# A change to a kernel

A Trainium2 kernel in raw Bass. Each change is traced through the code before it is run; then its result is given, and at the end why.

## The inputs

From the reference program:

~~~python
D_MODEL = 1024
BATCH = 1
SEQ = 512
DEPTH = 1
DEC_BATCH = 1
DEC_SEQ = 64
PAST_LEN = 512
CHUNK = 64
N_META = 16
HEAD_DIM = 64
A_HEADS = 4
B_HEADS = 8
A_WIDTH = A_HEADS * 2 * HEAD_DIM
B_WIDTH = B_HEADS * HEAD_DIM
MIX_WIDTH = A_WIDTH + B_WIDTH
QKV_WIDTH = 3 * MIX_WIDTH
ROT_DIM = HEAD_DIM // 4
ROPE_THETA = 500000.0
Q_BLOCK = 128
N_KEYS = 128
N_EXPERTS = N_KEYS * N_KEYS
PEER_HEADS = 8
PEER_TOPK = 16
D_KEY = 256
TOKEN_BLOCK = 256
EPS = 1e-6
NEG_BIG = -1e30
kernel_name = 'hybrid_diffattn_stickbreak_peer_stream'
_drawn_inputs = setup_inputs
def setup_inputs(seed: int = 0) -> dict:
    key = jax.random.key(seed)
    ks = jax.random.split(key, 19)
    nrm = lambda k, shape, scale=1.0: jax.random.normal(k, shape, jnp.float32) * scale
    t_cache = N_META + PAST_LEN
    return {
        'x_prompt': nrm(ks[0], (BATCH, SEQ, D_MODEL)),
        'x_sample': nrm(ks[1], (DEC_BATCH, DEC_SEQ, D_MODEL)),
        'cache_a_k': nrm(ks[2], (DEPTH, DEC_BATCH, t_cache, A_HEADS, 2 * HEAD_DIM)),
        'cache_a_v': nrm(ks[3], (DEPTH, DEC_BATCH, t_cache, A_HEADS, 2 * HEAD_DIM)),
        'cache_b_k': nrm(ks[4], (DEPTH, DEC_BATCH, t_cache, B_HEADS, HEAD_DIM)),
        'cache_b_v': nrm(ks[5], (DEPTH, DEC_BATCH, t_cache, B_HEADS, HEAD_DIM)),
        'meta_tokens': nrm(ks[6], (N_META, D_MODEL)),
        'g_attn': 1.0 + nrm(ks[7], (DEPTH, D_MODEL), 0.02),
        'w_qkv': nrm(ks[8], (DEPTH, D_MODEL, QKV_WIDTH), D_MODEL ** -0.5),
        'diff_lambda': nrm(ks[9], (DEPTH, 4, HEAD_DIM), 0.1),
        'a_norm_g': 1.0 + nrm(ks[10], (DEPTH, 2 * HEAD_DIM), 0.02),
        'b_norm_g': 1.0 + nrm(ks[11], (DEPTH, HEAD_DIM), 0.02),
        'w_o': nrm(ks[12], (DEPTH, MIX_WIDTH, D_MODEL), MIX_WIDTH ** -0.5),
        'g_ffn': 1.0 + nrm(ks[13], (DEPTH, D_MODEL), 0.02),
        'w_peer_q': nrm(ks[14], (DEPTH, D_MODEL, PEER_HEADS * D_KEY), D_MODEL ** -0.5),
        'peer_sub_keys': nrm(ks[15], (DEPTH, 2, N_KEYS, D_KEY // 2), (D_KEY // 2) ** -0.5),
        'peer_u': nrm(ks[16], (DEPTH, N_EXPERTS, D_MODEL), D_MODEL ** -0.5),
        'peer_v': nrm(ks[17], (DEPTH, N_EXPERTS, D_MODEL), PEER_HEADS ** -0.5),
        'g_final': 1.0 + nrm(ks[18], (D_MODEL,), 0.02),
    }
def setup_inputs(seed=0):
    import zlib
    import numpy as np
    out = dict(_drawn_inputs(seed))
    spreads = {}
    factors = {'diff_lambda': 3.393,
     'a_norm_g': 3.286,
     'b_norm_g': 3.03,
     'g_ffn': 8.462,
     'g_final': 8.307}
    for name, (base, spread) in spreads.items():
        noise = np.random.default_rng([zlib.crc32(name.encode()), seed]).standard_normal(out[name].shape)
        drawn = base * np.exp(spread * noise) if base else spread * noise
        out[name] = __import__('jax').numpy.asarray(drawn.astype(out[name].dtype))
    for name, factor in factors.items():
        out[name] = (out[name] * factor).astype(out[name].dtype)
    return out
~~~

## The kernel

This version passes the check below. Parts that the changes do not touch are left out, as marked.

~~~python
from contextlib import ExitStack
import numpy as np
import concourse.bass as bass
from concourse import mybir
F32 = mybir.dt.float32
F32R = mybir.dt.float32r
U32 = mybir.dt.uint32
ALU = mybir.AluOpType
ACT = mybir.ActivationFunctionType
AX_X = mybir.AxisListType.X
P = 128
D = 1024
KC = D // P
N_META, SEQ, DEC, PAST = 16, 512, 64, 512
HD = 64
AH, BH = 4, 8
KP = N_META + SEQ
T = KP + DEC
TQ = SEQ + DEC
HQ = TQ // 2
HT = T // 2
CHUNK = 64
EPS = 1e-6
LAM_INIT = 0.2
SCALE = HD ** -0.5
NEG = -1e30
LOWEST = -3.0e38
N_QKV, N_WO, N_PQ = 24, 8, 16
B_WO = N_QKV
B_PQ = B_WO + N_WO
# ... lines 31 to 37 stand in the diff
ND = 384
NG_A, NG_B = 128, 64
HEADS, TOPK = 8, 16
PAIRS = HEADS * TOPK
RT_A, RT_B, RT_D0, RT_D1, RT_D2 = 0, 1, 2, 3, 4
RT_TOK = [(ND, NG_A), (ND + NG_A, NG_B), (0, P), (P, P), (2 * P, P)]
RT_HEADS = [HEADS, HEADS // 2, HEADS, HEADS, HEADS]
EARLY = (RT_A, RT_D0, RT_D1)
N_CAND = 112
D2_EARLY = 6
# ... lines 48 to 95 left out
N_HEADS = AH + BH
# ... lines 97 to 99 left out
K_ROWS = [128, 128, 128, 128, 80]
# ... lines 101 to 109 left out
U_COLS = [336, 416, 400, 512]
LOG_BUFS = [2, 1, 1, 1]
# ... lines 112 to 117 left out
A_AT = 5
FIRST_BANK = [0, 2, 4]
NA = 4 * AH
# ... lines 121 to 125 left out
def mean_tile(c):
    return A_AT + 4 * c + 5
# ... lines 128 to 133 left out
def bass_hybrid_step(nc, x_t, consts, tables, gains, lam_p, cache_k, cache_v, cache_vt, w_tiles, sub_keys,
                     u_rows, v_rows, g_rows, y_out, kv_out):
# ... lines 136 to 138 left out
    with ExitStack() as ctx:
        base = [16512]
        def at(name, shape, dt, off):
            return nc.alloc_sbuf_tensor_at(name, shape, dt, offset=off)
# ... lines 143 to 167 left out
        region = base[0]
        assert region <= 229344 - 121472
        off = region
        qkv = at("qkv", [P, 24, T], F32, off)
# ... lines 172 to 180 left out
        k_cache = at("k_cache", [P, 8, T], F32, off)
        wo_hi = at("wo_hi", [P, KC, T], F32R, region)
# ... lines 183 to 189 left out
        ntmp = at("ntmp", [P, 2, T], F32, norm_off + 4 * T * 4)
        sq_sum = at("sq_sum", [P, T], F32, norm_off + 3 * T * 4)
        n1_off = region + 24 * T * 4
        nsq1 = at("nsq1", [P, 2, T], F32, n1_off)
        sq_sum1 = at("sq_sum1", [P, T], F32, n1_off + 2 * T * 4)
        nrs1 = at("nrs1", [P, 8], F32, n1_off + 3 * T * 4)
        off = m0_off
        log_hi, log_lo = [], []
        for u in range(4):
            for part, name in ((log_hi, "log_hi"), (log_lo, "log_lo")):
# ... lines 200 to 205 stand in the diff
        w_two = at("w_two", [P, HD], F32, xh_off + 10752 + 2 * T * 4)
        r_rot = at("r_rot", [HD, T], F32, xh_off + 10752 + 2 * T * 4 + 256)
        t_abs = [at(f"t_abs{k}", [P, 512], F32, xh_off + 2048 * k) for k in range(4)]
        prob = at("prob", [P, PROBS, 512], F32, xh_off + 10752)
        md_hi = at("md_hi", [P, KC, ND], F32R, region)
        md_lo = at("md_lo", [P, KC, ND], F32R, region + KC * ND * 4)
        ring_off = [region + 2 * KC * ND * 4 + 4096 * k for k in range(3)] + [m0_off + 4096 * k for k in range(4)]
        ring = [at(f"ring{k}", [P, D], F32, ring_off[k]) for k in range(RING_V)]
        raw_u = [raw[:, 0], raw[:, 1]] + [at(f"raw{k}", [P, KC, P], F32, m0_off + 8192 + 4096 * (k - 2))[:] for k in (2, 3)]
        mq_hi = at("mq_hi", [P, KC, TQ], F32R, m0_off)
# ... lines 216 to 218 left out
        sc_off = region + 36864
# ... lines 220 to 270 left out
        g_in = [at("g_in0", [P, N_GB, GL_TILES, GB_TOK], F32, sc_off),
                at("g_in1", [P, N_GB, GL_TILES, GB_TOK], F32, region)]
# ... lines 273 to 280 left out
        ps = ctx.enter_context(nc.psum_tensor("ps", [P, 8, 512], F32))
# ... lines 282 to 290 left out
        tables_in, caches_in, va_cache_in = sem("tables_in"), sem("caches_in"), sem("va_cache_in")
        rot_in, rot_back = sem("rot_in"), sem("rot_back")
# ... lines 293 to 299 left out
        nm_sq, nm_sum, nm_ln, nm_fac = sem("nm_sq"), sem("nm_sum"), sem("nm_ln"), sem("nm_fac")
        nm_x, nm_hi, nm_lo = sem("nm_x"), sem("nm_hi"), sem("nm_lo")
        factor1_ready = sem("factor1_ready")
        vt_done, vt_taken = sem("vt_done"), sem("vt_taken")
        rope_step, rope_done = sem("rope_step"), sem("rope_done")
        lam_in_s = sem("lam_in_s")
        samples_copied = sem("samples_copied")
# ... lines 307 to 311 left out
        a_step, a_w, a_t, a_wt, a_o, a_out = (sem("a_step"), sem("a_w"), sem("a_t"), sem("a_wt"), sem("a_o"),
                                              sem("a_out"))
        ak_stored, bkv_stored = sem("ak_stored"), sem("bkv_stored")
        av_stored = [sem(f"av_stored{h}") for h in range(AH)]
# ... lines 316 to 332 left out
        v_hi_ready, v_ready = sem("v_hi_ready"), sem("v_ready")
        act_in_s = [sem(f"act_in{k}") for k in range(3)]
        g_in_s = [sem("g_in0"), sem("g_in1")]
        b_sum, b_folded = sem("b_sum"), sem("b_folded")
        h_in, fin_step = sem("h_in"), sem("fin_step")
        y_sum, y_sq, y_std, y_rs, y_ready = sem("y_sum"), sem("y_sq"), sem("y_std"), sem("y_rs"), sem("y_ready")
        y_stored = sem("y_stored")
        block = ctx.enter_context(nc.Block())
        MULT, ADD, SUB = ALU.mult, ALU.add, ALU.subtract
        def merged(c):
# ... lines 343 to 348 stand in the diff
            return SAMPLED.index(w) + 1
        def a_rows(s):
            return [N_META, N_META + 2 * P, N_META + 3 * P, KP][s % 4], [2 * P, P, P, HD][s % 4]
        def groups_of(i, lag):
            g0 = G_PER * (i - G_AT - lag)
            return [g for g in range(g0, g0 + G_PER) if 0 <= g < N_GRP]
        ring_slots, last_use, landings = [], [None] * RING_V, [0] * RING_V
        for op in range(N_OPS):
            k = op % RING_U if op < RING_AT else (op - RING_AT) % RING_V
            landings[k] += 1
# ... lines 359 to 373 left out
        def _(sp):
# ... lines 375 to 379 left out
            def load_tile(n):
                sp.wait_ge(w_split, n + 1)
                w = QKV_TILES[n] if n < N_QKV else n
# ... lines 383 to 387 left out
            def move_out(p):
                w = QKV_TILES[p]
# ... lines 390 to 394 left out
                if w < 8:
                    h = w - 4
                    if h:
                        sp.wait_ge(rot_back, 64 * h)
                    for t, c in enumerate((h, 4 + h)):
                        for m in range(2):
                            o, r = 32 * t + 16 * m, HD * m
                            sp.dma_start(r_own[o:o + 16, :], qkv[r:r + 16, c, :]).then_inc(rot_in, 16)
                            sp.dma_start(r_rot[o:o + 8, :], qkv[r + 8:r + 16, c, :]).then_inc(rot_in, 16)
                            sp.dma_start(r_rot[o + 8:o + 16, :], qkv[r:r + 8, c, :]).then_inc(rot_in, 16)
                    sp.wait_ge(rope_done, h + 1)
                    for t, c in enumerate((h, 4 + h)):
                        for m in range(2):
                            o, r = 32 * t + 16 * m, HD * m
                            sp.dma_start(qkv[r:r + 16, c, :], r_own[o:o + 16, :]).then_inc(rot_back, 16)
                elif w < 12:
                    sp.dma_start(kv_out[1][:, w - 8, :], qkv[:, w, :]).then_inc(av_stored[w - 8], 16)
                else:
                    sp.dma_start(kv_out[w // 4 - 2][:, w % 4, :], qkv[:, w, :]).then_inc(bkv_stored, 16)
            for n in range(1, N_QKV + 2):
# ... lines 415 to 417 left out
            move_out(N_QKV - 2)
            move_out(N_QKV - 1)
            load_tile(N_QKV + 2)
# ... lines 421 to 426 left out
            for n in range(N_QKV + 3, B_U + 2):
# ... lines 428 to 438 left out
            def load_v(i):
                if i < 4:
                    sp.wait_ge(hot_used, N_GRP)
                elif i < V_SLOTS:
# ... lines 443 to 518 left out
        def _(pool):
            pool.wait_ge(x_in[KC - 1], 16)
            pool.dma_start(lam_in[:], lam_p.partition_broadcast(P)).then_inc(lam_in_s, 16)
            pool.dma_start(tab[:], tables).then_inc(tables_in, 16)
            pool.dma_start(k_cache[:, :, 0:KP], cache_k).then_inc(caches_in, 16)
            pool.dma_start(vs_t[:, :, 0:N_META], cache_vt).then_inc(caches_in, 16)
            pool.dma_start(vb_cache[:], cache_v[:, :, 512:1024]).then_inc(caches_in, 16)
            pool.wait_ge(norm_sems["n1"]["sq"], KC)
            pool.wait_ge(norm_sems["n1"]["lo"], KC)
            pool.dma_start(va_cache[:], cache_v[:, :, 0:512]).then_inc(va_cache_in, 16)
# ... lines 529 to 542 stand in the diff
            pool.dma_start(subk[:], sub_keys).then_inc(subk_in, 16)
            pool.wait_ge(norm_sems["n2"]["lo"], KC)
            pool.dma_start(g_bc[:], g_rows[0, :].partition_broadcast(P)).then_inc(bc_in, 16)
            for s, (table, blk, k) in enumerate(OPS):
                if s == 0:
                    pool.wait_ge(idx_ready, 1)
                if s == N_UA:
                    pool.wait_ge(idx_ready, 2)
                slot, _, before = ring_slots[s]
                if before is not None:
# ... lines 553 to 559 left out
        def _(pe):
# ... lines 561 to 593 left out
            def turn_values(n, c, tail):
                w = (8 if c < 4 else 16) + c
                pe.wait_ge(free_qkv, evicted(w))
                if c or tail:
                    pe.wait_ge(vt_taken, 2 * c + tail)
                if n > A_AT:
                    pe.wait_ge(nm_ln, 2 * len([j for j in range(AH) if mean_tile(j) < n + tail]))
                    pe.wait_ge(a_prob, a_maps(min(NA, n - A_AT)))
                if not tail:
                    for kt in range(4):
                        mm = nc.tensor.transpose(ps[:, 5, kt * P:(kt + 1) * P], qkv[:, w, kt * P:(kt + 1) * P], ident)
                else:
                    pe.wait_ge(caches_in, 48)
                    pe.wait_ge(samples_copied, samples_upto(w))
                    nc.tensor.transpose(ps[0:80, 5, 0:P], qkv[:, w, 512:T], ident)
                    mm = nc.tensor.transpose(ps[0:80, 5, P:2 * P], vs_t[:, c, :], ident)
                mm.then_inc(vt_done, 1)
            def a_scores(s):
# ... lines 612 to 616 left out
                pe.wait_ge(rot_back, 64 * h + 64)
                if kind == 2:
                    pe.wait_ge(vt_taken, 2 * len([n for n in V_COLS if n < A_AT + s]))
                if kind == 2 and h >= 1:
                    pe.wait_ge(nm_ln, 2 * h)
                if kind == 3:
                    pe.wait_ge(caches_in, 48)
                    pe.wait_ge(samples_copied, samples_upto(4 + h))
                for i, o, w in A_SUB[kind]:
                    for b0 in range(0, w, 512):
                        n = min(512, w - b0)
                        for m in range(2):
                            r = slice(HD * m, HD * m + HD)
                            if kind < 3:
                                dst = ps[:, 2 + 2 * m + b0 // 512, o:o + n]
                                q, k = qkv[r, h, N_META + P * i:N_META + P * (i + 1)], qkv[r, 4 + h, b0:b0 + n]
                            else:
                                dst = ps[r, 2 + b0 // 512, 0:n]
                                q, k = qkv[r, h, KP:T], k_cache[r, h, b0:b0 + n]
# ... lines 636 to 638 left out
            def a_turn(s):
                kind, main = s % 4, A_MAIN[s % 4]
                pe.wait_ge(a_w, s + 1)
                if s:
                    pe.wait_ge(a_wt, s)
                    pe.wait_ge(a_out, s)
                    pe.wait_ge(nm_ln, 2 * len([c for c in range(AH) if mean_tile(c) <= A_AT + s]))
# ... lines 646 to 661 left out
            def a_values(s):
# ... lines 663 to 665 left out
                pe.wait_ge(vt_taken, 2 * h + 2)
# ... lines 667 to 682 left out
            def means(c, bank, tail):
                pe.wait_ge(nm_sq, c + 1)
                for b, o, n in ((bank, 0, 512), (tail, 512, TQ - 512)):
                    if c < AH:
                        mm = nc.tensor.matmul(ps[:, b, 0:n], ones, qkv[:, c, o:o + n], start=True, stop=True)
                    else:
                        for r in (0, HD):
                            mm = nc.tensor.matmul(ps[r:r + HD, b, 0:n], ones[r:r + HD, 0:HD], qkv[r:r + HD, c, o:o + n],
                                                  start=True, stop=True)
                mm.then_inc(nm_sum, 1)
            def b_means(c, half):
                if half == 0:
                    pe.wait_ge(nm_sq, c + 1)
                else:
                    pe.wait_ge(nm_ln, 2 * c + 1)
                o = HQ * half
                for r in (0, HD):
                    mm = nc.tensor.matmul(ps[r:r + HD, 7, HD:HD + HQ], ones[r:r + HD, 0:HD], qkv[r:r + HD, c, o:o + HQ],
                                          start=True, stop=True)
                mm.then_inc(nm_sum, 1)
            def qk(h, kind, kt, dst, start):
                r, c = 64 * (h % 2), h // 2
                rows = K_ROWS[kt]
                if kind == "p":
                    k = qkv[r:r + 64, 16 + c, kt * P:kt * P + rows]
                    q = qkv[r:r + 64, 12 + c, N_META + Q_FROM[kt]:KP]
                else:
                    k = k_cache[r:r + 64, 4 + c, kt * P:kt * P + rows]
                    q = qkv[r:r + 64, 12 + c, KP:T]
                return nc.tensor.matmul(dst, k, q, start=start, stop=True, skip_group_check=True)
            def b_add(idx, lhs, rhs, rows, o, n):
                return nc.tensor.matmul(ps[0:rows, bank_of(idx), o:o + n], lhs, rhs, start=False, stop=True,
                                        skip_group_check=True)
            def b_logits(first):
                pair = (first, first + 1)
                for g, (kind, kt, o, n) in enumerate(GROUPS[b_at(first)[1]]):
                    for idx in pair:
                        qk(b_at(idx)[0], kind, kt, ps[0:K_ROWS[kt], bank_of(idx), o:o + n], g == 0)
                for idx in pair:
                    u = b_at(idx)[1]
                    if u == 0:
                        mm = b_add(idx, ident_r[0:80, 0:80], negm_r[0:80, 0:80], 80, 256, 80)
                    else:
                        for _, kt, o, n in GROUPS[u]:
                            nm, m0 = (P - 16, 16) if kt == 0 else (P, 0)
                            mm = b_add(idx, ident_r[:], negm_r[:, m0:m0 + nm], P, o, nm)
                    mm.then_inc(b_z, 1)
            def b_sums(idx):
# ... lines 731 to 739 stand in the diff
                            b_add(idx, ones_r[0:r2, :], rhs, P, 0, 64 * k2)
                        b_add(idx, tri_r[:], logs(lg, 0, P, 0, 256), P, 0, 256)
# ... lines 742 to 748 stand in the diff
                                b_add(idx, ones_r[0:r2, :], logs(lg, v, r2, at_k, n - c), P, o + c, n - c)
                            v, at_k = P_AT[kt]
                            mm = b_add(idx, tri_r[:], logs(lg, v, P, at_k, n), P, o, n)
                mm.then_inc(b_cum, 1)
            def b_values(first):
                pair = (first, first + 1)
                u = b_at(first)[1]
                pe.wait_ge(b_prob, first + 2)
                if first == 0:
                    pe.wait_ge(vt_taken, 16)
                    pe.wait_ge(a_out, NA)
                if u == 0 and first >= 8:
                    pe.wait_ge(b_out, first // 8)
                for g, (kind, kt, o, n) in enumerate(GROUPS[u]):
                    rows = K_ROWS[kt]
                    for idx in pair:
# ... lines 765 to 769 left out
                        else:
                            v = v_nat[0:rows, kt, vc:vc + 64]
                            dst, start = ps[r:r + 64, 6, Q_FROM[kt]:512], kt == 4
                        mm = nc.tensor.matmul(dst, v, prob[0:rows, idx % PROBS, o:o + n], start=start, stop=True,
                                              skip_group_check=True)
                        if g == len(GROUPS[u]) - 1:
                            mm.then_inc(b_av, 1)
            def projection(n):
                def ready(h):
                    if n >= 3:
                        pe.wait_ge(free_qkv, h + 1 if n == 3 else 2 * n + h - 1)
                    if n == N_QKV - 1:
                        pe.wait_ge(a_out, NA)
                def beside(i):
                    if n == 1 and i == 36:
                        stat("n1", sq_sum1, T, 7).then_inc(norm_sems["n1"]["sum"], 1)
                    if n == 2 and i == 23:
                        pe.wait_ge(norm_sems["n1"]["rs"], 2)
                        spread("n1", 6, T, 1, lambda b, m: nrs1[0:m, b:b + 1].broadcast_to((m, P)))
                    if i == 3 and 0 <= n - A_AT - 1 < NA:
                        a_turn(n - A_AT - 1)
                    if i == 10 and 0 <= n - A_AT < NA:
                        a_scores(n - A_AT)
                    if i in (16, 42) and n in V_COLS:
                        turn_values(n, V_COLS[n], i // 42)
                    if i == 28 and 0 <= n - A_AT - 1 < NA:
                        a_values(n - A_AT - 1)
                    for c in range(AH):
                        if i == 22 and n == mean_tile(c):
# ... lines 799 to 816 stand in the diff
                     chunk=split_of("n1") if n == 0 else None, beside=beside)
            pe.wait_ge(consts_in, 32)
            for n in range(N_QKV):
                projection(n)
            for j in range(2, N_BP + B_LAG + 1):
                for c in range(AH, KC - 2):
                    if j == 4 * (c - AH) + 9:
                        b_means(c, 0)
                if j < N_BP:
                    if j == 3:
                        pe.wait_ge(free_qkv, 2 * N_QKV)
                        pe.wait_ge(samples_copied, len(SAMPLED))
                    if j >= 3:
                        pe.wait_ge(b_prob, 2 * j - 4)
                        b_logits(2 * j)
                for c in range(AH, KC - 2):
                    if j == 4 * (c - AH) + 10:
# ... lines 834 to 853 left out
            pe.wait_ge(nm_ln, 2 * KC - 2)
# ... lines 855 to 976 left out
        def _(act):
            def hi_part(n, slot, k):
                act.wait_ge(raw_in[slot], k * 16)
                act.wait_ge(half_done, n * 2 + 2)
                nc.scalar.copy(w_hi[:, slot], raw[:, slot]).then_inc(hi_ready, 1)
            nc.scalar.preload_act_table_set("sqrt_and_others")
            act.wait_ge(consts_in, 32)
            n1 = norm_sems["n1"]
            for c in range(KC):
                act.wait_ge(x_in[c], 16)
                nc.scalar.mul(m0_hi[:, c, :], xh[:, c, :], gn[:, G_ATTN + c:G_ATTN + c + 1]).then_inc(n1["hi"], 1)
                if c == 1:
                    hi_part(0, 0, 1)
            for c in range(KC):
                if c >= 2:
                    act.wait_ge(n1["added"], c - 1)
# ... lines 993 to 998 stand in the diff
                                     scale=1.0 / D).then_inc(n1["std"], 1)
            nc.scalar.preload_act_table_set("natural_log_exp_and_others")
            def take_values(c, tail):
                act.wait_ge(vt_done, 2 * c + tail + 1)
                if not tail:
                    dst, src = v_nat[:, 0:4, P * c:P * c + P], ps[:, 5, 0:512]
                else:
                    dst, src = v_nat[0:80, 4:6, P * c:P * c + P], ps[0:80, 5, 0:2 * P]
                nc.scalar.copy(dst, src.rearrange("p (k c) -> p k c", c=P)).then_inc(vt_taken, 1)
# ... lines 1008 to 1033 left out
            def a_given(s):
# ... lines 1035 to 1037 left out
                nc.scalar.copy(qkv[:, 8 + s // 4, q0:q0 + n], ps[:, 7, 256:256 + n]).then_inc(a_out, 1)
            def nm_square(c):
                if c < AH:
                    act.wait_ge(a_out, 4 * c + 4)
                else:
                    act.wait_ge(b_out, c - AH + 1)
                    act.wait_ge(ak_stored, 16 * AH)
                nc.scalar.square(qkv[:, c, 0:TQ], merged(c)).then_inc(nm_sq, 1)
            def nm_log(c, src, o, n):
                nc.scalar.activation(qkv[:, c, o:o + n], src, ACT.Ln, bias=eps,
                                     scale=1.0 / (P if c < AH else HD)).then_inc(nm_ln, 1)
            def nm_logs(c, bank, tail):
                act.wait_ge(nm_sum, c + 1 if c < AH else c + 3)
# ... lines 1051 to 1055 left out
            def nm_factor(c):
                act.wait_ge(nm_ln, 2 * c + 2)
                nc.scalar.activation(qkv[:, c, 0:TQ], qkv[:, c, 0:TQ], ACT.Exp, scale=-0.5).then_inc(nm_fac, 1)
# ... lines 1059 to 1061 left out
            def b_units(j):
                pair = (2 * j, 2 * j + 1)
                units = UNITS[j % 4]
                for idx in pair:
                    act.wait_ge(b_z, idx + 1)
                    if idx >= 4:
                        act.wait_ge(b_lo, idx - 3)
                    for rows, o, n in units:
                        e = nc.scalar.activation(t_abs[idx % 4][0:rows, o:o + n], ps[0:rows, bank_of(idx), o:o + n], ACT.Abs)
                    e.then_inc(b_abs, 1)
                for idx in pair:
                    act.wait_ge(b_abs, idx + 1)
                    for rows, o, n in units:
                        t = t_abs[idx % 4][0:rows, o:o + n]
                        e = nc.scalar.activation(t, t, ACT.Exp, scale=-1.0)
                    e.then_inc(b_exp, 1)
                for idx in pair:
                    act.wait_ge(b_exp, idx + 1)
                    for rows, o, n in units:
                        t = t_abs[idx % 4][0:rows, o:o + n]
# ... lines 1082 to 1088 stand in the diff
                    nc.scalar.copy(ident_r[:], ident)
                    nc.scalar.copy(negm_r[:], negm).then_inc(b_consts, 1)
                if n == 3:
                    act.wait_ge(lam_step, 2)
                    nc.scalar.activation(lam[:, 2:4], lam[:, 0:2], ACT.Exp).then_inc(lam_exp, 1)
                s = n - A_AT
                if 0 <= s - 1 < NA:
                    a_turned(s - 1)
                if n in V_COLS:
# ... lines 1098 to 1103 stand in the diff
                        nm_factor(c)
                    if n == mean_tile(c) + 1:
                        nm_high(c)
                if 0 <= s - 1 < NA:
                    a_given(s - 1)
                for c in range(AH):
                    if n == mean_tile(c) - 1:
# ... lines 1111 to 1118 stand in the diff
                        act.wait_ge(b_cum, idx + 1)
                        if idx >= PROBS:
                            act.wait_ge(b_av, idx - PROBS + 1)
                        for rows, o, n in UNITS[b_at(idx)[1]]:
                            e = nc.scalar.activation(prob[0:rows, idx % PROBS, o:o + n], ps[0:rows, bank_of(idx), o:o + n],
                                                     ACT.Exp)
                        e.then_inc(b_prob, 1)
                if j == N_BP + 1:
                    nm_logs(KC - 2, 4, 5)
                for c in range(AH, KC - 2):
# ... lines 1129 to 1136 stand in the diff
                    b_units(j)
# ... lines 1138 to 1143 stand in the diff
            nm_square(KC - 1)
            nm_high(KC - 2)
            nm_logs(KC - 1, 4, 5)
            nm_factor(KC - 1)
            nm_high(KC - 1)
            def residual_highs(c):
                x = xh[:, c, N_META:T]
                nc.scalar.mul(mq_hi[:, c], x, gn[:, G_FFN + c:G_FFN + c + 1]).then_inc(mq_hi_done, 1)
                if c >= 2:
                    act.wait_ge(norm_sems["n2"]["added"], c - 1)
                nc.scalar.square(nsq[:, c % 2, 0:TQ], x).then_inc(norm_sems["n2"]["sq"], 1)
            for u in range(N_WO):
                if u >= 1:
                    hi_part(B_WO + u + 1, (u + 1) % 2, (B_WO + u + 1) // 2 + 1)
# ... lines 1158 to 1169 left out
            for u in range(N_PQ):
                n = B_PQ + u
                hi_part(n + 1, (u + 1) % 2, (n + 1) // 2 + 1)
# ... lines 1173 to 1287 left out
        def _(dve):
            TT, TS = nc.vector.tensor_tensor, nc.vector.tensor_scalar
            def lo_part(n, slot, src=None):
                dve.wait_ge(hi_ready, n + 1)
                TT(w_lo[:, slot], raw[:, slot] if src is None else src, w_hi[:, slot].bitcast(F32), SUB).then_inc(w_split, 1)
# ... lines 1293 to 1299 left out
            def lambdas():
                dve.wait_ge(lam_in_s, 16)
                lp = lam_in[:].rearrange("p (a b d) -> p a b d", a=2, b=2)
                TT(lp[:, :, 0, :], lp[:, :, 0, :], lp[:, :, 1, :], MULT).then_inc(lam_step, 1)
                dve.wait_ge(lam_step, 1)
                nc.vector.tensor_reduce(lam[:, 0:2], lp[:, :, 0, :], AX_X, ADD).then_inc(lam_step, 1)
                dve.wait_ge(lam_exp, 1)
                TT(lam[:, 4:5], lam[:, 3:4], lam[:, 2:3], SUB).then_inc(lam_step, 1)
                dve.wait_ge(lam_step, 3)
                TS(lam[:, 5:6], lam[:, 4:5], -LAM_INIT, None, ADD).then_inc(lam_step, 1)
                TS(gn[:, G_A:G_A + 1], gn[:, G_A:G_A + 1], 1.0 - LAM_INIT, None, MULT).then_inc(lam_step, 1)
                dve.wait_ge(lam_step, 5)
                nc.vector.memset(lam[0:HD, 6:7], 1.0)
                nc.vector.tensor_copy(lam[HD:P, 6:7], lam[HD:P, 5:6]).then_inc(lam_step, 1)
                dve.wait_ge(lam_step, 6)
            dve.wait_ge(consts_in, 32)
            n1 = norm_sems["n1"]
            for c in range(KC):
                dve.wait_ge(n1["hi"], c + 1)
                nc.vector.scalar_tensor_tensor(m0_lo[:, c, :], xh[:, c, :], gn[:, G_ATTN + c:G_ATTN + c + 1],
                                               m0_hi[:, c, :].bitcast(F32), MULT, SUB).then_inc(n1["lo"], 1)
                if c == 1:
                    lo_part(0, 0)
            for c in range(1, KC):
# ... lines 1324 to 1333 stand in the diff
            k_step = 0
            def a_step_done(ins):
                nonlocal k_step
                ins.then_inc(a_step, 1)
                k_step += 1
                dve.wait_ge(a_step, k_step)
            def a_greatest(s):
                dve.wait_ge(a_s, 2 * s + 2)
                if s % 4 == 3:
                    nc.vector.tensor_reduce(stat[:, 0:1], psf[:, 1024:1024 + T], AX_X, ALU.max, negate=True).then_inc(a_neg, 1)
                    return
                for _, o, w in A_SUB[s % 4]:
                    e0 = o + w
                    if w > 512:
                        nc.vector.memset(ps_maps[0:CHUNK, :, e0 - CHUNK:512], NEG)
                        last = nc.vector.memset(ps_maps[0:CHUNK, :, 512:e0], NEG)
                    else:
                        last = nc.vector.memset(ps_maps[0:CHUNK, :, e0 - CHUNK:e0], NEG)
                a_step_done(last)
                for t, (_, o, w) in enumerate(A_SUB[s % 4]):
                    last = nc.vector.tensor_reduce(stat[:, 2 * t:2 * t + 2], ps_maps[:, :, o:o + w], AX_X, ALU.max, negate=True)
                last.then_inc(a_neg, 1)
            def a_combine(s):
                kind = s % 4
                n, subs = A_MAPS[kind], A_SUB[kind]
                dve.wait_ge(a_prob, a_maps(s + 1))
                a_step_done(nc.vector.reciprocal(stat[:, 8:8 + n], stat[:, 4:4 + n]))
                if kind == 3:
                    TS(w_two[:], two, stat[:, 8:9], lam[:, 6:7], MULT, MULT).then_inc(a_w, 1)
                    return
                for t, (_, o, w) in enumerate(subs):
                    TS(stat[:, 12 + t:13 + t], stat[:, 9 + 2 * t:10 + 2 * t], lam[:, 5:6], None, MULT)
                    last = TS(p_a[:, 0, o:o + w], p_a[:, 0, o:o + w], stat[:, 8 + 2 * t:9 + 2 * t], None, MULT)
                a_step_done(last)
                for t, (_, o, w) in enumerate(subs):
                    last = nc.vector.scalar_tensor_tensor(p_a[:, 0, o:o + w], p_a[:, 1, o:o + w], stat[:, 12 + t:13 + t],
                                                          p_a[:, 0, o:o + w], MULT, ADD)
                last.then_inc(a_w, 1)
            def nm_scaled(c):
                dve.wait_ge(nm_fac, c + 1)
                nc.vector.scalar_tensor_tensor(merged(c), merged(c), gn[:, G_A:G_A + 1] if c < AH else gn[:, G_B:G_B + 1],
                                               qkv[:, c, 0:TQ], MULT, MULT).then_inc(nm_x, 1)
            def nm_low(c):
                dve.wait_ge(nm_hi, c + 1)
                TT(wo_lo[:, c, 0:TQ], merged(c), wo_hi[:, c, 0:TQ].bitcast(F32), SUB).then_inc(nm_lo, 1)
            def take_half(u, h):
                dve.wait_ge(half_done, 2 * u + h + 5)
                dst, src = qkv[:, QKV_TILES[u], h * HT:(h + 1) * HT], ps[:, proj_bank(u) + h, 0:HT]
                f = factor1[:, h * HT:(h + 1) * HT]
                if QKV_TILES[u] // 4 in (0, 3):
                    nc.vector.scalar_tensor_tensor(dst, src, SCALE, f, MULT, MULT).then_inc(free_qkv, 1)
                else:
                    TT(dst, src, f, MULT).then_inc(free_qkv, 1)
            def rope(h):
                dve.wait_ge(rot_in, 192 * h + 192)
                TT(r_own[:], r_own[:], tab[:, 0, :], MULT).then_inc(rope_step, 1)
# ... lines 1390 to 1419 stand in the diff
                    t = t_abs[idx % 4][0:rows, o:o + n]
                    last = nc.vector.scalar_tensor_tensor(t, ps[0:rows, bank_of(idx), o:o + n], 0.0, t, ALU.max, ADD)
                last.then_inc(b_soft, 1)
# ... lines 1423 to 1429 stand in the diff
                if c >= LOG_BUFS[u]:
                    dve.wait_ge(b_cum, 8 * (c + 1 - LOG_BUFS[u]))
                for rows, o, n in UNITS[u]:
                    t, hi, _ = log_parts(idx, rows, o, n)
                    last = nc.vector.tensor_copy(hi, t)
                last.then_inc(b_hi, 1)
            def log_low(idx):
                dve.wait_ge(b_hi, idx + 1)
                for rows, o, n in UNITS[b_at(idx)[1]]:
                    t, hi, lo = log_parts(idx, rows, o, n)
                    last = TT(lo, t, hi.bitcast(F32), SUB)
                last.then_inc(b_lo, 1)
            def b_taken(c):
                dve.wait_ge(b_av, 8 * c + 8)
                if c >= 1:
                    dve.wait_ge(nm_ln, 2 * min(AH + c, KC - 2))
                else:
# ... lines 1447 to 1452 stand in the diff
                if j == 3:
                    lo_part(B_WO + 1, 1)
                if j == 12:
                    nm_scaled(AH)
                if j == 14:
# ... lines 1458 to 1464 stand in the diff
            for c in (KC - 2, KC - 1):
                nm_scaled(c)
                nm_low(c)
            def route_low(c):
                dve.wait_ge(mq_hi_done, c + 1)
                nc.vector.scalar_tensor_tensor(mq_lo[:, c], xh[:, c, N_META:T], gn[:, G_FFN + c:G_FFN + c + 1],
                                               mq_hi[:, c].bitcast(F32), MULT, SUB).then_inc(mq_lo_done, 1)
            for u in range(N_WO):
                if u >= 1:
                    lo_part(B_WO + u + 1, (u + 1) % 2)
# ... lines 1475 to 1511 left out
            for u in range(N_PQ):
                lo_part(B_PQ + u + 1, (u + 1) % 2)
# ... lines 1514 to 1637 left out
            def gathered(s):
                table, blk, k = OPS[s]
                slot, n, _ = ring_slots[s]
                rows = ring[slot][:]
# ... lines 1642 to 1650 left out
                if table == "u":
                    nc.vector.tensor_tensor_reduce(rows, rows, x_n[:, blk], 1.0, 0.0, MULT, ADD,
# ... lines 1653 to 1657 left out
                if k < 2:
                    TS(dst, rows, by, None, MULT).then_inc(gath_used, 1)
                else:
                    dve.wait_ge(gath_used, s - 1)
                    nc.vector.scalar_tensor_tensor(dst, rows, by, dst, MULT, ADD).then_inc(gath_used, 1)
# ... lines 1663 to 1669 left out
            def product(i):
# ... lines 1671 to 1675 left out
                elif i % 4 == 0:
# ... lines 1677 to 1694 left out
            for i in range(N_EXP):
                for g in groups_of(i, 0):
                    one_hot(g)
                if i + 1 < N_EXP:
                    lo_part(B_U + i + 1, (i + 1) % 2, raw_u[(i + 1) % RAW_SLOTS])
# ... lines 1700 to 1786 left out
def kernel(x_prompt, x_sample, cache_a_k, cache_a_v, cache_b_k, cache_b_v, meta_tokens, g_attn, w_qkv,
# ... lines 1788 to 1796 left out
    def k_t(c):
        return np.asarray(c).reshape(KP, 4, P).transpose(2, 1, 0)
    cache_k = np.concatenate([k_t(cache_a_k[0, 0]), k_t(cache_b_k[0, 0])], axis=1)
    va, vb = np.asarray(cache_a_v)[0, 0].reshape(KP, 512), np.asarray(cache_b_v)[0, 0].reshape(KP, 512)
# ... lines 1801 to 1824 left out
    a_shape, b_shape = (1, 1, -1, AH, 2 * HD), (1, 1, -1, BH, HD)
    parts = [(a_k, a_shape), (a_v, a_shape), (b_k, b_shape), (b_v, b_shape)]
    return ((np.ascontiguousarray(y[None, :SEQ]), np.ascontiguousarray(y[None, SEQ:]))
            + tuple(np.ascontiguousarray(a[:KP].reshape(s)) for a, s in parts)
            + tuple(np.ascontiguousarray(a[KP:].reshape(s)) for a, s in parts))
~~~

## The check

Each version is built for the chip and then run in the instruction-level simulator with its race detector on. The run must end, and the outputs must be finite and agree with the reference within bounds. A version can fail by a data race, a semaphore race, a deadlock, NaN or inf, wrong values, a read of memory that it has not written, or a refusal by the build. The simulator fills memory that was never written with NaN and refuses most reads of bytes that still belong to an earlier tile.

## Change 1, to the kernel above

~~~diff
--- before.py
+++ after.py
@@ -31,7 +31,7 @@
 B_U = B_PQ + N_PQ
 N_EXP = 128
 QKV_TILES = [0, 4, 8, 1, 5, 9, 2, 6, 10, 3, 7, 11, 20, 21, 22, 23, 16, 12, 17, 13, 18, 14, 19, 15]
-SAMPLED = [w for w in QKV_TILES if w // 4 in (1, 2, 4, 5)]
+SAMPLED = [8, 4, 9, 5, 10, 6, 11, 7] + [w for w in QKV_TILES if w // 4 in (4, 5)]
 V_COLS = {4: 0, 8: 1, 12: 2, 16: 3, 17: 4, 18: 5, 20: 6, 21: 7}
 def evicted(w):
     return 2 * QKV_TILES.index(w) + 2
@@ -200,6 +200,7 @@
                 part.append(at(f"{name}{u}", [P, LOG_BUFS[u], 2, U_COLS[u]], F32R, off))
                 off += LOG_BUFS[u] * 2 * U_COLS[u] * 4
         assert off <= region
+        log_first = [at(f"log_first{k}", [P, 2, U_COLS[0]], F32R, region + 5 * T * 4 + 8 * U_COLS[0] * k) for k in range(2)]
         wt_a = at("wt_a", [P, 5, P], F32, xh_off)
         va_cache = at("va_cache", [P, 4, 512], F32, xh_off + 2560)
         p_a = at("p_a", [P, 2, T], F32, xh_off + 10752)
@@ -343,6 +344,10 @@
             return qkv[:, 8 + c if c < 4 else 16 + c, N_META:T]
         def proj_bank(n):
             return FIRST_BANK[n] if n < 3 else 6 if n == N_QKV - 1 else 0
+        def logs_of(part, u, h):
+            if u == 0 and h < 2:
+                return log_first[part]
+            return (log_hi, log_lo)[part][u][:, (h // 2) % LOG_BUFS[u]]
         def bank_of(idx):
             return (idx + 2) % 6
         def samples_upto(w):
@@ -529,14 +534,14 @@
             for w in QKV_TILES:
                 c = w % 4
                 pool.wait_ge(free_qkv, evicted(w))
-                if w // 4 == 1:
-                    pool.wait_ge(rot_back, 64 * c + 64)
-                    nc.gpsimd.tensor_copy(k_cache[:, c, KP:T], qkv[:, w, KP:T]).then_inc(samples_copied, 1)
-                    pool.dma_start(kv_out[0][:, c, :], qkv[:, w, :]).then_inc(ak_stored, 16)
-                elif w // 4 in (2, 5):
+                if w // 4 in (2, 5):
                     nc.gpsimd.tensor_copy(vs_t[:, c + w // 20 * 4, N_META:80], qkv[:, w, KP:T]).then_inc(samples_copied, 1)
                 elif w // 4 == 4:
                     nc.gpsimd.tensor_copy(k_cache[:, 4 + c, KP:T], qkv[:, w, KP:T]).then_inc(samples_copied, 1)
+                if w // 4 == 2:
+                    pool.wait_ge(rot_back, 64 * c + 64)
+                    nc.gpsimd.tensor_copy(k_cache[:, c, KP:T], qkv[:, 4 + c, KP:T]).then_inc(samples_copied, 1)
+                    pool.dma_start(kv_out[0][:, c, :], qkv[:, 4 + c, :]).then_inc(ak_stored, 16)
             pool.wait_ge(bkv_stored, 16 * 8)
             pool.wait_ge(ak_stored, 16 * 4)
             pool.wait_ge(half_done, 4 + 2 * B_PQ)
@@ -731,9 +736,9 @@
                 h, u = b_at(idx)
                 pe.wait_ge(b_lo, idx + 1)
                 def logs(lg, v, rows, o, n):
-                    return lg[v][0:rows, (h // 2) % LOG_BUFS[v], h % 2, o:o + n]
+                    return logs_of(lg, v, h)[0:rows, h % 2, o:o + n]
                 if u == 0:
-                    for lg in (log_hi, log_lo):
+                    for lg in range(2):
                         for k2 in range(4, 0, -1):
                             r2 = K_ROWS[k2]
                             rhs = logs(lg, 0, r2, S_AT[k2], 64).unsqueeze(1).broadcast_to((r2, k2, 64))
@@ -742,7 +747,7 @@
                         mm = b_add(idx, tri_r[0:80, 0:80], logs(lg, 0, 80, 256, 80), 80, 256, 80)
                 else:
                     for _, kt, o, n in GROUPS[u]:
-                        for lg in (log_hi, log_lo):
+                        for lg in range(2):
                             for k2 in range(4, kt, -1):
                                 c, r2 = Q_FROM[k2] - Q_FROM[kt], K_ROWS[k2]
                                 v, at_k = P_AT[k2]
@@ -799,18 +804,18 @@
                             pe.wait_ge(vt_taken, 2 * len([m for m in V_COLS if m <= n]) - (n in V_COLS))
                             pe.wait_ge(a_wt, min(NA, 4 * c + 5))
                             means(c, 5, 6)
-                    if i == 42 and n == N_QKV - 2:
+                    if i == 4 and n == N_QKV - 2:
                         pe.wait_ge(b_consts, 1)
                         pe.wait_ge(caches_in, 48)
                         pe.wait_ge(samples_copied, samples_upto(16))
                         pe.wait_ge(free_qkv, evicted(12))
                         pe.wait_ge(a_prob, a_maps(NA))
+                        b_logits(0)
+                    if i == 4 and n == N_QKV - 1:
+                        pe.wait_ge(vt_taken, 16)
                         pe.wait_ge(nm_ln, 2 * AH)
-                        pe.wait_ge(vt_taken, 16)
-                        b_logits(0)
-                    if i == 14 and n == N_QKV - 1:
                         b_logits(2)
-                    if i == 40 and n == N_QKV - 1:
+                    if i == 34 and n == N_QKV - 1:
                         pe.wait_ge(free_qkv, 2 * N_QKV - 2)
                         b_logits(4)
                 tile(n, n % 2, proj_bank(n), m0_hi, m0_lo, 0, HT, ready,
@@ -993,6 +998,7 @@
                 nc.scalar.square(nsq1[:, c % 2, :], xh[:, c, :]).then_inc(n1["sq"], 1)
                 if c == 3:
                     hi_part(1, 1, 1)
+            hi_part(2, 0, 2)
             act.wait_ge(n1["sum"], 1)
             for m, o, n in ((P, 0, 4), (T - 4 * P, 4, 1)):
                 nc.scalar.activation(nrs1[0:m, o:o + n], ps[0:m, 7, o:o + n], ACT.Sqrt, bias=eps[0:m],
@@ -1082,7 +1088,8 @@
                         e = nc.scalar.activation(t, t, ACT.Ln, bias=1.0)
                     e.then_inc(b_ln, 1)
             for n in range(1, N_QKV):
-                hi_part(n + 1, (n + 1) % 2, (n + 1) // 2 + 1)
+                if n >= 2:
+                    hi_part(n + 1, (n + 1) % 2, (n + 1) // 2 + 1)
                 if n == 2:
                     nc.scalar.mul(ones_r[:], ones, -1.0)
                     nc.scalar.mul(tri_r[:], tri, -1.0)
@@ -1098,6 +1105,8 @@
                     take_values(V_COLS[n], 0)
                 if 0 <= s < NA:
                     a_exps(s)
+                if n == N_QKV - 2:
+                    b_units(0)
                 for c in range(AH):
                     if n == mean_tile(c):
                         nm_logs(c, 5, 6)
@@ -1111,8 +1120,6 @@
                         nm_square(c)
                 if n in V_COLS:
                     take_values(V_COLS[n], 1)
-                if n == N_QKV - 2:
-                    b_units(0)
             for j in range(1, N_BP + B_LAG):
                 if j >= B_LAG:
                     for idx in (2 * (j - B_LAG), 2 * (j - B_LAG) + 1):
@@ -1129,8 +1136,6 @@
                     k = j - 4 * (c - AH)
                     if k in (9, 10):
                         nm_half(c, k - 9)
-                    if k == 11:
-                        nm_factor(c)
                     if k == 13:
                         nm_high(c)
                 if j < N_BP:
@@ -1138,6 +1143,8 @@
                 if j == 2:
                     hi_part(B_WO + 1, 1, (B_WO + 1) // 2 + 1)
                 for c in range(AH, KC - 1):
+                    if c < KC - 2 and j == 4 * (c - AH) + 11:
+                        nm_factor(c)
                     if j == 4 * (c - AH) + 7:
                         nm_square(c)
             nm_factor(KC - 2)
@@ -1324,10 +1331,10 @@
                 add_squares("n1", c, nsq1, sq_sum1, T)
                 if c == 3:
                     lo_part(1, 1)
+            lo_part(2, 0)
             dve.wait_ge(n1["std"], 2)
             for m, o, n in ((P, 0, 4), (T - 4 * P, 4, 1)):
                 nc.vector.reciprocal(nrs1[0:m, o:o + n], nrs1[0:m, o:o + n]).then_inc(n1["rs"], 1)
-            lo_part(2, 0)
             dve.wait_ge(factored["n1"], 1)
             nc.vector.tensor_copy(factor1[:], psf[:, 512 * 6:512 * 6 + T]).then_inc(factor1_ready, 1)
             dve.wait_ge(factor1_ready, 1)
@@ -1390,30 +1397,6 @@
                 TT(r_rot[:], r_rot[:], tab[:, 1, :], MULT).then_inc(rope_step, 1)
                 dve.wait_ge(rope_step, 2 * h + 2)
                 TT(r_own[:], r_own[:], r_rot[:], ADD).then_inc(rope_done, 1)
-            for u in range(N_QKV):
-                s = u - A_AT
-                if u == 1:
-                    lo_part(3, 1)
-                elif u >= 3:
-                    lo_part(u + 1, (u + 1) % 2)
-                if 0 <= s < NA:
-                    a_greatest(s)
-                take_half(u, 0)
-                if 0 <= s < NA:
-                    a_combine(s)
-                for c in range(AH):
-                    if u == mean_tile(c) + 1:
-                        nm_scaled(c)
-                    if u == mean_tile(c) + 2:
-                        nm_low(c)
-                if u % 3 == 0 and 0 < u <= 3 * AH:
-                    if u == 3:
-                        dve.wait_ge(tables_in, 16)
-                    rope(u // 3 - 1)
-                take_half(u, 1)
-                if u == 2:
-                    lambdas()
-            nm_low(AH - 1)
             def softplus(idx):
                 dve.wait_ge(b_ln, idx + 1)
                 for rows, o, n in UNITS[b_at(idx)[1]]:
@@ -1423,7 +1406,7 @@
             def log_parts(idx, rows, o, n):
                 h, u = b_at(idx)
                 return (t_abs[idx % 4][0:rows, o:o + n],
-                        *(lg[u][0:rows, (h // 2) % LOG_BUFS[u], h % 2, o:o + n] for lg in (log_hi, log_lo)))
+                        *(logs_of(lg, u, h)[0:rows, h % 2, o:o + n] for lg in range(2)))
             def log_high(idx):
                 u, c = b_at(idx)[1], idx // 8
                 dve.wait_ge(b_soft, idx + 1)
@@ -1447,6 +1430,37 @@
                     dve.wait_ge(bkv_stored, 16 * 8)
                 nc.vector.tensor_copy(qkv[:, 20 + c, N_META:KP], ps[:, 6, :])
                 nc.vector.tensor_copy(qkv[:, 20 + c, KP:T], ps[:, 7, 0:64]).then_inc(b_out, 1)
+            def first_units():
+                dve.wait_ge(ak_stored, 16 * AH)
+                for part in (softplus, log_high, log_low):
+                    for idx in range(2):
+                        part(idx)
+            for u in range(N_QKV):
+                s = u - A_AT
+                if u == 1:
+                    lo_part(3, 1)
+                elif u >= 3:
+                    lo_part(u + 1, (u + 1) % 2)
+                if 0 <= s < NA:
+                    a_greatest(s)
+                if u == N_QKV - 1:
+                    first_units()
+                take_half(u, 0)
+                if 0 <= s < NA:
+                    a_combine(s)
+                for c in range(AH):
+                    if u == mean_tile(c) + 1:
+                        nm_scaled(c)
+                    if u == mean_tile(c) + 2:
+                        nm_low(c)
+                take_half(u, 1)
+                if u % 3 == 0 and 0 < u <= 3 * AH:
+                    if u == 3:
+                        dve.wait_ge(tables_in, 16)
+                    rope(u // 3 - 1)
+                if u == 2:
+                    lambdas()
+            nm_low(AH - 1)
             for j in range(N_BP):
                 if j >= 6 and j % 4 == 2:
                     b_taken(j // 4 - 1)
@@ -1458,7 +1472,8 @@
                     nm_low(AH)
                 for part in (softplus, log_high, log_low):
                     for idx in (2 * j, 2 * j + 1):
-                        part(idx)
+                        if j >= 1:
+                            part(idx)
             nm_scaled(AH + 1)
             nm_low(AH + 1)
             b_taken(BH // 2 - 1)
~~~

### Trace

1. Hunks in order.
 - `SAMPLED`: order of the `samples_copied` counts.
 - `log_first`: two SBUF tiles at `region + 5*T*4`, over `qkv`.
 - `logs_of`: picks the log buffer for u = 0, h < 2.
 - Pool loop: the K copy and `ak_stored` DMA move to the V tile's turn.
 - `b_sums`: buffers through `logs_of`.
 - `beside`: `b_logits(0)` to n=22 i=4, `b_logits(2)` to n=23 i=4, `b_logits(4)` to i=34; the `nm_ln` and `vt_taken` waits move to n=23.
 - ACT: `hi_part(2,0,2)` before the `n1["sum"]` wait; n=1 skipped.
 - ACT: `b_units(0)` before `nm_logs` at n=22.
 - ACT: `nm_factor` of c=4,5 after `b_units(j)`.
 - DVE: `lo_part(2,0)` before the std wait; QKV loop moved below the helpers; `rope` after `take_half(u,1)`; `first_units` at u=23; j=0 skipped in the later loop.

2. Sample counts. Pool walks 0,4,8,1,5,9,... At w=8 it copies V (count 1), waits `rot_back` 64, copies K tile 4 (count 2); then 9,5,10,6,11,7, then 20..23,16,... This equals the new list, and `samples_upto(16)` = 13. Could the new `rot_back` wait close a cycle? `turn_values(8,1)` tail needs 3, hence rope(0) at u=3; n=12 needs 5, hence rope(1) at u=6; n=16 needs 7, rope(2) at u=9; n=17 needs 9, rope(3) at u=12. `a_scores` of kind 3 at n=8,12,16,20 needs 2,4,6,8. Every rope is several tiles earlier.

3. Rope after the second half. rope(h) at u=3h+3 now needs projection 3h+3 whole. On PE, `a_scores` first needs rope(h) at n=5+4h: 5, 9, 13, 17 against u = 3, 6, 9, 12. No PE wait in projection 3h+3 needs rope(h). The SP loop body that places `move_out` among the loads is left out, so SP's position cannot be formed exactly. The loop runs to n=25 and tiles 22 and 23 are moved out after it, which fits a lag of about four tiles; with that lag the tile 3h+3 weights are already loaded. Nothing printed makes a cycle.

4. Early tile 2 split. `hi_part(2,0,2)` waits `half_done` 6, which is tile 0's second half, since `take_half(0,1)` waits 6. Projection 0 does not use the norm sum; the sum is issued inside projection 1 at i=36. `lo_part(1,1)` at c=3 precedes. DVE's `lo_part(2,0)` waits `hi_ready` 3, given before ACT waits for the sum. ACT then does `hi_part(3)` at n=2, matching `lo_part(3,1)` at u=1. Counts agree.

5. `log_first` bytes. T=592, so a `qkv` tile is 2368 bytes. The two buffers take 2*336*4 = 2688 each: region+11840 to 14528 and 14528 to 17216, over tiles 5, 6 and part of 7. Are older readers finished? `a_scores(15)` is at n=20, and DVE has passed `a_combine(15)` and its `a_prob` wait at u=20. The kv_out DMAs are covered by `dve.wait_ge(ak_stored, 16 * AH)`. Pool's own copies of columns 528:592: tile 7's start at 18688, outside; those of tiles 5 and 6 are covered by `samples_copied` 13 before `b_logits(0)`, then `b_z`, `b_ln`, softplus.
 Later writer: `nm_square(5)` waits `b_out` 2, which follows the first pair's sums. `nm_square(4)` touches tile 4 only. Writers and reader share `logs_of`, and the shapes and F32R dtype match the old buffers. Closed.

6. `t_abs` for `b_units(0)`. `t_abs[0]` and `[1]` occupy xh_off to +4096, over `wt_a` and the head of `va_cache`. Their last PE reader is `a_values(15)` at n=21; ACT's `a_given(15)` in n=21 takes the result of that. `b_units(0)` at n=22 follows it on ACT. Closed.

7. Banks of the moved logits. `bank_of(idx)` gives `b_logits(0)` banks 2,3, `b_logits(2)` banks 4,5, `b_logits(4)` banks 0,1. At n=22 i=4 the scores in banks 2,3 have been read (`a_prob` all), and projection 22 is in banks 0,1. Banks 4,5 at n=23 i=4 are guarded by `vt_taken` 16 and `nm_ln` 8 on the lines directly before. Banks 0,1 wait `free_qkv` 46. So the logits themselves are guarded.

8. What else did the moved `nm_ln` wait guard? `mean_tile(3)` = 5+12+5 = 22. At n=22 i=22, PE runs `means(3, 5, 6)`, whose tail writes `ps[:, 6, 0:64]`. ACT reads it in `nm_logs(c, 5, 6)`, incrementing `nm_ln` to 8. Then `proj_bank` returns `6 if n == N_QKV - 1`: projection 23 puts half 0 in bank 6, columns 0:296, as `take_half` reads it at `proj_bank(u) + h`.
 Before, `pe.wait_ge(nm_ln, 2 * AH)` stood at n=22 i=42, before any matmul of projection 23. Now it stands at n=23 i=4, after the first steps of that projection have begun to write.

9. Does another wait order ACT's read of bank 6 before projection 23's first matmul? Printed candidates:
 - `ready(0)` at n=23: `free_qkv` 2*23+0-1 = 45, and `a_out` 16.
 - `a_out` 16 is from `a_given(15)` in ACT's n=21, before `nm_logs(3)` in n=22.
 - `free_qkv` 45 is `take_half(22,0)`. Ahead of it at u=22 DVE has `lo_part(23,1)`, which waits `hi_ready` 24, from `hi_part(23)` at the head of ACT's n=22. That is before `b_units(0)` and before `nm_logs(3)`.
 - DVE's `nm_scaled(3)` is at u=23; u=22 has no nm work (mean tiles plus one are 11, 15, 19, 23, plus two 12, 16, 20, 24).
 - A weight wait inside `tile` for tile 23 reaches `lo_part(23)`, the same point.
 None reaches `nm_ln` 8. The inside of `tile` is left out, but it is generic over tiles, and the passing code put this guard explicitly in `beside`.

10. Could `beside(4)` run before bank 6 is written? Indices run to at least 42. The halves of `ready(h)` are paced by `free_qkv` 45 and 46, and `i` counts matmul steps through the projection, so i=4 lies after steps 0 to 3 of half 0. Those steps write `ps[:, 6, 0:296]`, including the 64 columns ACT reads.
 The change also delays ACT's read: `b_units(0)`, with Abs, Exp and Ln for two units, now comes first in ACT's queue. The Trainium skill's PSUM page says a TensorE write and a ScalarE read of one bank and quadrant at once collide, and nothing arbitrates. Here the bytes overlap as well. PE's matmul order does not help, since the reader is another engine.

11. Remaining places. `first_units` needs `b_ln` 2, from `b_units(0)` at ACT n=22, which needs only PE n=22 i=4: no cycle. `b_logits(2)` at n=23 needs `nm_ln` 8, whose means are in n=22: no cycle. `nm_factor` after `b_units(j)` keeps its `nm_ln` wait, and `nm_half` precedes it. The skipped j=0 parts are those done in `first_units`, so `b_soft`, `b_hi` and `b_lo` counts agree.

12. Weighing. Counts, aliases and cycles close. The one fault is bank 6: projection 23's first matmuls overwrite the tail of `means(3)` with no wait ordering them after ACT's `nm_logs(3)`. The missing order holds on every schedule, even where timing happens to deliver the right value, and the race detector should report it. The forecast is a data race.

Verdict before the run: it fails with a data race (chance of passing: 9 in 100).

### Result

The version failed with a data race.

~~~text
PsumBankConflict: PSUM bank conflict (core 0): PE WRITE(ps) and the earlier Activation READ(ps) both use PSUM bank 6, partitions 0-31, and nothing orders them: the earlier instruction is Activation instruction #177 and engine PE is only synchronized with Activation instructions through #163.
Prior Instruction I-13231 : ACT Activation out=[dt.float32@qkv_66_set+2288:[[14208, 128], [1, 64]]] in=[dt.float32@ps_set+3072:[[4096, 128], [1, 64]], dt.float32@cst_51_set+1040:[[1041, 128], [1, 1]], 0.0078125, 0] func=ActivationFunctionType.Ln  update:S[nm_ln]++1
Current Instruction I-4658 :  PE Matmult wait:S[a_out]>=16 out=[dt.float32@ps_set+3072:[[4096, 128], [1, 296]]] in=[dt.float32r@m0_hi_64_set:[[4736, 128], [1, 296]], dt.float32r@w_hi_62_set+1024:[[2048, 128], [1, 128]]] start_tensor_calc=True stop_tensor_calc=False tile_size=(128, 128) tile_position=(0, 0) 
~~~

## Trying a fix

Steps 8 to 10 found this fault. ACT's `Ln`, from `ps` offset 3072 (bank 6), 64 columns, is the tail of `nm_logs(3)`. PE's 296-column matmul with `a_out` >= 16 opens projection 23, before the moved `nm_ln` wait. `ready` must supply that wait.

~~~diff
--- before.py
+++ after.py
@@ -786,4 +786,5 @@
                     if n == N_QKV - 1:
                         pe.wait_ge(a_out, NA)
+                        pe.wait_ge(nm_ln, 2 * AH)
                 def beside(i):
                     if n == 1 and i == 36:
~~~

The reported matmul already carries `ready`'s `a_out` wait, so `nm_ln` 8 beside it orders bank 6's reuse after ACT's read. Both means of tile 3 and `b_logits(0)` are issued in projection 22, so ACT can reach that count without projection 23, and no cycle appears. No count changes. The remaining risk is a hidden fault in `log_first`'s overlay or the reordered ACT work, whose traced guards close. Chance of passing: 84 in 100.

The patched version passed the check.

The run confirms that holding projection 23 until `nm_ln` is 8 clears the check; the patched version was not run on a chip. It cures the fault. What it gives up is any overlap of projection 23's start with ACT's `nm_logs(3)`. "`ready` must supply that wait" is too strong: the old place, `i == 42` of n = 22, would also do. The later `nm_ln` wait before `b_logits(2)` is now redundant.

## Why change 1 failed

A wait on TensorE covers every later write of that engine, not only the call printed below it. Before the change, `pe.wait_ge(nm_ln, 2 * AH)` stood at i = 42 of n = 22 and so protected bank 6 from all of projection 23.

A chip would be exposed too (not run): the Trainium skill's PSUM page says a TensorE write and a ScalarE read on one bank and quadrant are not arbitrated, and here columns 0:64 are also overwritten.

The trace in hindsight. Steps 8 and 9 decided it and hold: they name the moved wait and the 64 columns of bank 6, and find no other wait that covers the read. Step 3 rested on a guessed lag of SP's left-out `move_out` calls, and step 10 on the left-out inside of `tile` for the place of i = 4. The patched version keeps the rope move, the log alias, the early logits and `first_units`, so its pass settles the doubt of step 3 for the simulator. The message settles that of step 10: at the racing matmul PE had not yet waited for that Ln, so i = 4 comes after it. No second fault showed.

To carry over. When a semaphore wait is moved later in an engine's queue, list every access of that engine that it guarded, including a projection that switches to another PSUM bank. Check that this wait, or another that implies the same order, still precedes the first such access.
